# A change to a kernel

A Trainium2 kernel in raw Bass. Each change is traced through the code before it is run; then its result is given, and at the end why.

## The inputs

From the reference program:

~~~python
D_MODEL = 1024
BATCH = 1
SEQ = 512
DEPTH = 1
GRID_W = 64
CTX_LEN = 256
H_RET = 4
RET_DK = 128
RET_DV = 128
RET_W = H_RET * RET_DV
H_GDN = 4
GDN_DK = 128
GDN_DV = 128
GDN_W = H_GDN * GDN_DV
SHORT_CONV = 3
CHUNK = 128
ROPE_BASE = 10000.0
N_STATE = 2 * RET_W + 2 * GDN_W + 4 * H_GDN
N_QUERY = 2 * RET_W + 2 * GDN_W + 2 * D_MODEL
N_IN = N_STATE + N_QUERY
N_EXPERTS = 64
TOP_K = 8
N_GROUPS = 8
TOPK_GROUPS = 4
D_EXPERT = 256
D_SHARED = 256
ROUTED_SCALE = 2.5
EXPERT_BLOCK = 128
EPS = 1e-6
D_MIX = D_MODEL
CONV_CH = D_MIX // 2
CONV_WIDTH = 31
N_HEADS = 8
HEAD_DIM = (D_MIX - CONV_CH) // N_HEADS
ATTN_W = N_HEADS * HEAD_DIM
NA_ROWS = 8
NA_COLS = 16
QB_W = 16
KB_W = 32
N_EXPERTS_2 = 16
D_EXPERT_2 = 2048
EC_FACTOR = 2
N_MOD = 6
NEG_INF = -1e30
W_IN_COLS = 2 * CONV_CH + 3 * ATTN_W
_drawn_inputs = setup_inputs
def setup_inputs(seed=0):
    out = dict(first_inputs(seed))
    for name, value in second_inputs(seed + 1).items():
        if name != "x":
            out[name + "_2"] = value
    return out
def setup_inputs(seed=0):
    import zlib
    import numpy as np
    out = dict(_drawn_inputs(seed))
    spreads = {}
    factors = {'norm_mix_post': 3.65,
     'norm_ffn_post': 5.486,
     'ret_gn_w': 4.362,
     'gdn_norm_w': 4.1,
     'ctx_2': 3.268,
     'b_mod_2': 4.5,
     'norm_mix_g_2': 8.0,
     'conv_b_2': 8.0,
     'conv_ln_g_2': 8.0,
     'conv_ln_b_2': 8.0,
     'rpb_2': 8.0,
     'norm_ffn_g_2': 8.0}
    for name, (base, spread) in spreads.items():
        noise = np.random.default_rng([zlib.crc32(name.encode()), seed]).standard_normal(out[name].shape)
        drawn = base * np.exp(spread * noise) if base else spread * noise
        out[name] = jnp.asarray(drawn.astype(out[name].dtype))
    for name, factor in factors.items():
        out[name] = (out[name] * factor).astype(out[name].dtype)
    return out
~~~

## The kernel

This version passes the check below. Parts that the changes do not touch are left out, as marked.

~~~python
from contextlib import ExitStack
import concourse.bass as bass
import numpy as np
from concourse import mybir
ALU = mybir.AluOpType
ACT = mybir.ActivationFunctionType
F32 = mybir.dt.float32
I32 = mybir.dt.int32
U32 = mybir.dt.uint32
AX = mybir.AxisListType.X
EPS = 1e-6
NX, NC = 4, 2
# ... lines 13 to 26 left out
        same = (r64 // (2 * s)) == (c64 // (2 * s))
# ... lines 28 to 51 left out
    cols, at = {}, 0
# ... lines 53 to 55 left out
    return np.concatenate([np.asarray(v, np.float32) for v in t.values()], 1), cols
# ... lines 57 to 61 left out
def band_tables():
    band, row, column = [], [], []
# ... lines 64 to 71 left out
    rows = [grouped(g, 2) for g in range(7)]
    return np.stack([64 * r + c for r, c in rows], 1).astype(np.int32)
CONSTS, CCOLS = mask_tables()
NCONST = CONSTS.shape[1]
class Signal:
    def __init__(self, sem, unit):
        self.sem, self.unit, self.n, self.table, self.total = sem, unit, 0, {}, None
    def up(self, *step):
        self.n += self.unit
        assert self.total is None or self.n <= self.table[step], (step, self.n)
        if self.total is None:
            self.table[step] = self.n
        return self.sem, self.unit
    def at(self, *step):
        return self.sem, self.table[step] if self.total is not None else 0
    def now(self):
        return self.sem, self.n
# ... lines 89 to 105 left out
class Area:
    def __init__(self, arena, lo, hi):
        self.arena, self.at, self.hi = arena, lo, hi
    def __call__(self, n):
        a = self.at
        self.at += n
        assert self.at <= self.hi, (self.at, self.hi)
        return self.arena[:, a:a + n]
def per_row(ap, n, m):
    return ap.rearrange("p (n o) -> p n o", o=1).broadcast_to([128, n, m])
def per_col(ap, n):
    return ap.rearrange("p (o m) -> p o m", o=1).broadcast_to([128, n, ap.shape[1]])
def heads(ap):
    return ap.rearrange("p (h n) -> p h n", h=4)
def hs(h):
    return slice(h * 128, (h + 1) * 128)
class Kernel:
    W = 53100
    def __init__(self, nc, ctx, I, out):
        self.nc, self.I, self.out = nc, I, out
        self.S = Signals(nc, ctx)
        self.arena = ctx.enter_context(nc.sbuf_tensor("arena", [128, self.W], F32))
        self.ps = [ctx.enter_context(nc.psum_tensor(f"b{i}", [128, 512], F32)) for i in range(8)]
        cst = Area(self.arena, 0, self.W)
        self.CT = cst(NCONST)
        self.C = {k: self.CT[:, a:a + n] for k, (a, n) in CCOLS.items()}
        self.ident = self.C["ident"]
        self.C["iota64"] = self.C["iota"][:, 0:64]
        self.X0 = cst.at
        self.X = cst(4096).rearrange("p (t d) -> p t d", t=4)
        self.R0 = cst.at
        self.G1, self.A2, self.S2, self.G2 = cst(1024), cst(1024), cst(1024), cst(1024)
        self.msb = cst(1536).rearrange("p (b n) -> p b n", b=3)
# ... lines 139 to 143 left out
        self.eps = self.tiny(1)
# ... lines 145 to 155 left out
    def tiny(self, n):
        self.small_at += n
        assert self.small_at <= 1024
        return self.small[:, self.small_at - n:self.small_at]
class Norm:
    def __init__(self, K, name, tiles, bufs, trash, ssc, dstT, banks, shared=True):
        self.shared = shared
        self.K, self.name, self.tiles, self.bufs, self.trash = K, name, tiles, bufs, trash
        self.ssc, self.dstT, self.banks = ssc, dstT, banks
        S = K.S
        self.mm, self.dve, self.act, self.pool = S("norm_mm"), S("norm_dve"), S("norm_act"), S("norm_pool")
    def bank(self, i, half):
        return self.K.ps[self.banks[(2 * i + half) % len(self.banks)]]
    def square(self, e, i):
        n, r = self.name, self.ssc[:, i:i + 1]
        e.wait_ge(*self.act.now())
        e.activation(self.trash, self.tiles[i][0], ACT.Square, accum_out=r).then_inc(*self.act.up(n, "sq", i))
        e.wait_ge(*self.act.at(n, "sq", i))
        e.activation(r, r, ACT.Sqrt, bias=self.K.eps, scale=1.0 / 1024).then_inc(*self.act.up(n, "rms", i))
    def scale(self, e, i):
        n, nb, r = self.name, len(self.bufs), self.ssc[:, i:i + 1]
        src, A, _, _ = self.tiles[i]
        e.wait_ge(*self.act.at(n, "rms", i))
        e.reciprocal(r, r).then_inc(*self.dve.up(n, "rms", i))
        e.wait_ge(*self.dve.at(n, "rms", i))
        if i >= nb:
            e.wait_ge(*self.mm.at(n, i - nb, 1))
        e.scalar_tensor_tensor(out=self.bufs[i % nb], in0=src, scalar=r, in1=A, op0=ALU.mult, op1=ALU.mult).then_inc(*self.dve.up(n, "scaled", i))
# ... lines 184 to 186 left out
        e.tensor_tensor(b, b, self.tiles[i][2], ALU.add).then_inc(*(self.pool if self.shared else self.dve).up(n, "row", i))
    def row(self, e, i):
        e.wait_ge(*(self.pool if self.shared else self.dve).at(self.name, "row", i))
    def transpose(self, e, i):
        n, nb, N = self.name, len(self.bufs), len(self.banks)
        self.row(e, i)
        for half in range(2):
            before = 2 * i + half - N
            if before >= 0:
                e.wait_ge(*(self.dve if self.shared and before % 2 else self.act).at(n, *self.last(before % 2), before // 2))
            for q in range(4):
                x = e.transpose(self.bank(i, half)[:, hs(q)], self.bufs[i % nb][:, hs(half * 4 + q)], self.K.ident)
            x.then_inc(*self.mm.up(n, i, half))
    def last(self, half):
        return ("out",) if self.shared or half else ("first",)
    def out_act(self, e, i):
        n, col = self.name, self.tiles[i][3]
        for half in range(1 if self.shared else 2):
            e.wait_ge(*self.mm.at(n, i, half))
            e.activation(self.dstT[:, half * 4:half * 4 + 4, col:col + 128], heads(self.bank(i, half)[:, :]),
                         ACT.Copy).then_inc(*self.act.up(n, *self.last(half), i))
    def out_dve(self, e, i):
        n, col = self.name, self.tiles[i][3]
        e.wait_ge(*self.mm.at(n, i, 1))
        e.tensor_copy(self.dstT[:, 4:8, col:col + 128], heads(self.bank(i, 1)[:, :])).then_inc(*self.dve.up(n, "out", i))
# ... lines 212 to 232 left out
    def out(self, e, i):
        e.wait_ge(*self.act.at(self.name, "out", i))
        if self.shared:
            e.wait_ge(*self.dve.at(self.name, "out", i))
    def done(self, e):
        self.out(e, len(self.tiles) - 1)
class Rows:
    def __init__(self, K, name, rows, gains, banks):
        self.K, self.name, self.rows, self.gains, self.banks = K, name, rows, gains, banks
        S = K.S
        self.mm, self.dve, self.act = S("rows_mm"), S("rows_dve"), S("rows_act")
    def spread(self, e, n):
        N = len(self.banks)
        _, j, sel, _, _ = self.rows[n]
# ... lines 247 to 256 left out
        dst, _, _, gain, _ = self.rows[n]
# ... lines 258 to 262 left out
    def take_dve(self, e, n):
        dst, _, _, gain, plus = self.rows[n]
        if gain is not None:
            for h in range(2):
                cs = slice(h * 512, (h + 1) * 512)
# ... lines 268 to 271 left out
    def done(self, e):
        for n, row in enumerate(self.rows):
            last = all((r[3] is None) != (row[3] is None) for r in self.rows[n + 1:])
            if last:
                e.wait_ge(*(self.act if row[3] is None else self.dve).at(self.name, n, 1))
def first_rows(K):
    S, C, I, ps, msb, HT = K.S, K.C, K.I, K.ps, K.msb, K.HT
    rows_at = K.area(K.R0, K.R0 + 4096)
    hb, trash = [rows_at(1024) for _ in range(3)], rows_at(1024)
    low, high = K.area(K.keep1, K.keep1 + 17716), K.area(K.keep1 + 27708)
# ... lines 282 to 287 left out
    mm, dve, act_ = S("first_mm"), S("first_dve"), S("first_act")
    tiles = [K.X[:, i, :] for i in range(4)] + [cx[:, i, :] for i in range(2)]
    K.first = dve
    x_rows = I["x"].rearrange("(t p) d -> p t d", p=128)
    pairs = lambda ap: ap.rearrange("p (n o) -> p n o", o=2)
    def bank(i, half):
        return ps[2 + (2 * i + half) % 6]
# ... lines 295 to 326 left out
    def out_act(e, i):
        e.wait_ge(*mm.at("T", i, 0))
        e.activation(HT[:, 0:4, i * 128:i * 128 + 128], heads(bank(i, 0)[:, :]), ACT.Copy).then_inc(*act_.up("out", i))
    def out_dve(e, i):
        e.wait_ge(*mm.at("T", i, 1))
        e.tensor_copy(HT[:, 4:8, i * 128:i * 128 + 128], heads(bank(i, 1)[:, :])).then_inc(*dve.up("out", i))
# ... lines 333 to 348 left out
            e.tensor_copy(msb[r, 0, :], ps[0][r, :]).then_inc(*dve.up("row", g))
# ... lines 350 to 393 left out
def projections(K):
    S, C, I, ps, HT = K.S, K.C, K.I, K.ps, K.HT
    ar = K.area(K.keep1)
    K.FM = FM = ar(12 * 772).rearrange("p (b n) -> p b n", b=12)
    K.RK = RK = ar(3072).rearrange("p (t n) -> p t n", t=6)
    K.RV = RV = ar(3072).rearrange("p (t n) -> p t n", t=6)
    K.RQ = RQ = ar(2048).rearrange("p (t n) -> p t n", t=4)
    GABf = ar(96)
    K.GAB = GABf.rearrange("p (t n) -> p t n", t=6)
    K.keep2 = ar.at
# ... lines 404 to 410 left out
    K.lg, K.alog, K.dtb = lgs[:, 0:8], lgs[:, 8:16], lgs[:, 16:24]
    came_w = [S.dma("win0"), S.dma("win1")]
    came_ab, came_cw, came_lg = S.dma("wab"), S.dma("convw"), S.dma("decays")
    mm, dve, act_, pool_ = S("proj_mm"), S("proj_dve"), S("proj_act"), S("proj_pool")
    K.proj_act, K.proj_dve, K.proj_pool, K.came_lg = act_, dve, pool_, came_lg
    SC = 128.0 ** -0.5
    groups = []
# ... lines 418 to 425 left out
    for ci, (kind, M, tiles) in enumerate((("rk", RK, 6), ("rv", RV, 6)), 4):
        groups += [(kind, ci, M[:, t, :], t, "A") for t in range(tiles)]
    of = lambda ci: [i for i, g in enumerate(groups) if g[1] == ci]
# ... lines 429 to 440 left out
        for i, (kind, ci, dst, where, _) in enumerate(groups):
# ... lines 442 to 471 left out
    def take_act(e, i):
        e.wait_ge(*mm.at(i))
        e.activation(groups[i][2], ps[i % 8][:, 0:width(i)], ACT.Copy,
                     scale=SC if groups[i][0] == "rk" else 1.0).then_inc(*act_.up("out", i))
# ... lines 476 to 518 left out
    K.wrq, K.came_wrq = wr[0], came_w[0]
    K.rope_k = Rope(K, "k", RK)
    K.rope_q = Rope(K, "q", RQ)
    return pe, dve_, act, pool, sp
class Rope:
    def __init__(self, K, name, M):
        C, S = K.C, K.S
# ... lines 526 to 537 left out
        e.tensor_tensor(self.t1, u[2], u[1], ALU.subtract).then_inc(*v.up(n, "first"))
        e.tensor_tensor(self.t2, self.t2, u[0], ALU.add).then_inc(*v.up(n, "done"))
# ... lines 540 to 544 left out
class ModRows:
    def __init__(self, K, mring, mres):
        S, I = K.S, K.I
        self.K, self.mring = K, mring
# ... lines 549 to 554 left out
        self.mm, self.dve = S("modrow_mm"), S("modrow_dve")
# ... lines 556 to 564 left out
        _, bm, _, b, dst = self.blocks[j]
# ... lines 566 to 576 left out
        _, _, _, b, dst = self.blocks[j]
# ... lines 578 to 597 left out
def by_heads(K):
    S, FM, ps = K.S, K.FM, K.ps
    ar = K.area(K.keep2)
    ar(128), ar(36)
    K.KT = KT = ar(3072).rearrange("p (h n) -> p h n", h=4)
    K.QT = QT = ar(2048).rearrange("p (h n) -> p h n", h=4)
    K.KM = KM = ar(3072).rearrange("p (t n) -> p t n", t=6)
    K.VM = VM = ar(3072).rearrange("p (t n) -> p t n", t=6)
    K.keep3 = ar.at
# ... lines 607 to 609 left out
    SC = 128.0 ** -0.5
    mm, dve, act_, pool_ = S("heads_mm"), S("heads_dve"), S("heads_act"), S("heads_pool")
    K.heads_mm, K.heads_dve, K.heads_act, K.heads_pool = mm, dve, act_, pool_
    col = lambda t: 1 + 128 * t if t < 4 else 515 + 128 * (t - 4)
    groups = [("v", t) for t in range(6)] + [("k", t) for t in range(6)] + [("q", t) for t in range(4)]
# ... lines 615 to 692 left out
        for name, M, tiles, last in (("k", KM, 6, 11), ("q", GQ, 4, 15)):
# ... lines 694 to 709 left out
def retention(K):
    S, C, ps = K.S, K.C, K.ps
# ... lines 712 to 722 left out
    K.keep4 = ar.at
    ra = K.area(K.R0, K.R0 + 4096)
    K.RO = RO = ra(2048).rearrange("p (t n) -> p t n", t=4)
    K.GO = ra(2048).rearrange("p (t n) -> p t n", t=4)
# ... lines 727 to 729 left out
    K.LA = LA = K.tiny(48).rearrange("p (t n) -> p t n", t=6)
    K.BE = BE = K.tiny(48).rearrange("p (t n) -> p t n", t=6)
# ... lines 732 to 734 left out
    mm, dve, act_, pool_ = S("ret_mm"), S("ret_dve"), S("ret_act"), S("ret_pool")
    K.ret = (mm, dve, act_, pool_)
    orders = ((4, 5, 0, 1, 2, 3), (5, 4, 3, 2, 1, 0))
    T = [("kt", t) for t in range(6)] + [("qt", t) for t in range(4)]
    groups = T + [("scan", s, d) for s in range(5) for d in range(2)]
    groups += [("sc", 0), ("sc", 1), ("o", 0), ("sc", 2), ("o", 1), ("sc", 3), ("o", 2), ("o", 3)]
    bank = {g: ps[i % 7] for i, g in enumerate(groups)}
# ... lines 742 to 795 left out
        e.activation(CD, lg, ACT.Exp, scale=128.0).then_inc(*act_.up("cd"))
# ... lines 797 to 805 left out
        e.activation(w1, w1, ACT.Exp, scale=-1.0).then_inc(*act_.up("exp"))
# ... lines 807 to 815 left out
        e.tensor_tensor(DT, DT, per_col(C["up"], 4), ALU.mult).then_inc(*dve.up("dt", 0))
# ... lines 817 to 885 left out
def delta_rule(K):
    S, C, ps = K.S, K.C, K.ps
# ... lines 888 to 917 left out
    first = {}
# ... lines 919 to 985 left out
    def pe_small(e, n, u):
        s, d, t = units[n]
        B = sets[n % 3]
        X, XT, P, BT = B["XX"][:, 0:256], B["XX"][:, 256:512], B["A"][:, 0:256], B["BT"]
# ... lines 990 to 1017 left out
    def pe_large(e, n, u):
        s, d, t = units[n]
        B = sets[n % 3]
# ... lines 1021 to 1076 left out
    def act_small(e, n, kind, lv):
        s, d, t = units[n]
        B = sets[n % 3]
# ... lines 1080 to 1088 left out
    def act_large(e, n, ph):
        s, d, t = units[n]
        B = sets[n % 3]
# ... lines 1092 to 1125 left out
    def dve_small(e, n, ph):
        s, d, t = units[n]
        B = sets[n % 3]
        XX = B["XX"]
# ... lines 1130 to 1154 left out
    def dve_large(e, n, ph):
        s, d, t = units[n]
        B = sets[n % 3]
# ... lines 1158 to 1214 left out
    def pool_small(e, n, ph):
        s, d, t = units[n]
        B = sets[n % 3]
# ... lines 1218 to 1233 left out
    def pool_large(e, n, ph):
        s, d, t = units[n]
        B = sets[n % 3]
# ... lines 1237 to 1253 left out
def mixer_out(K):
    S, C, I, ps, HT, X = K.S, K.C, K.I, K.ps, K.HT, K.X
# ... lines 1256 to 1511 left out
    def dve_(e):
# ... lines 1513 to 1540 left out
        for t in range(4):
            for c in range(2):
                for kind, at in (("ro", 0), ("go", 1024)):
                    cs = slice(at + c * 512, at + (c + 1) * 512)
                    e.wait_ge(*mm.at(kind, t, c))
                    e.tensor_tensor(GT[:, t, cs], GT[:, t, cs], bank[kind, t, c][:, :], ALU.mult).then_inc(*dve.up(kind, t, c))
                cs = slice(c * 512, (c + 1) * 512)
# ... lines 1548 to 1604 left out
def experts(K):
    S, C, I, ps = K.S, K.C, K.I, K.ps
    H2T = K.H2T
# ... lines 1608 to 1616 left out
    wrt = ar(512).rearrange("p (k n) -> p k n", k=8)
# ... lines 1618 to 1630 left out
    GS, KP, KQ, V8, IX, IXf, RS = ar(32), ar(32), ar(32), ar(32), ar(32), ar(32), ar(4)
    NR, CAPB, D, G1, G2, H, Z = (ar(64) for _ in range(7))
# ... lines 1633 to 1637 left out
    E0, TB, GI, WS = (later(160) for _ in range(4))
# ... lines 1639 to 1926 left out
    def weights(e):
        e.tensor_tensor(tke(TMP), tke(OH), byk(SC_), ALU.mult).then_inc(*dve.up("picked"))
        e.wait_ge(*dve.now())
        e.tensor_reduce(WK, o3(TMP), AX, ALU.add).then_inc(*dve.up("w", 0))
        e.wait_ge(*dve.now())
        e.tensor_reduce(RS, WK.rearrange("p (t k) -> p t k", t=4), AX, ALU.add).then_inc(*dve.up("w", 1))
        e.wait_ge(*dve.now())
        e.reciprocal(RS, RS).then_inc(*dve.up("w", 2))
        e.wait_ge(*dve.now())
        e.tensor_scalar(RS, RS, 2.5, None, ALU.mult).then_inc(*dve.up("w", 3))
        e.wait_ge(*dve.now())
        e.tensor_tensor(WK.rearrange("p (t k) -> p t k", t=4), WK.rearrange("p (t k) -> p t k", t=4), per_row(RS, 4, 8),
                        ALU.mult).then_inc(*dve.up("w", 4))
# ... lines 1940 to 2170 left out
def combine(K):
    S, ps, X = K.S, K.ps, K.X
# ... lines 2173 to 2192 left out
    def act(e):
        begin(e)
        for t in range(4):
# ... lines 2196 to 2200 left out
            e.activation(r, r, ACT.Sqrt, bias=K.eps, scale=1.0 / 1024).then_inc(*act_.up("rms", t))
# ... lines 2202 to 2208 left out
    def square(e, t):
        e.wait_ge(*dve.at("x", t))
        norm_x.square(e, t)
    def total(e, t):
# ... lines 2213 to 2219 left out
        e.tensor_tensor(YB[t], YA[t], K.G2, ALU.mult).then_inc(*dve.up("gained", t))
    def residual(e, t):
        r = ss2[:, 16 + t:17 + t]
        e.wait_ge(*act_.at("rms", t))
        e.reciprocal(r, r).then_inc(*dve.up("rms", t))
        e.wait_ge(*dve.now())
        e.scalar_tensor_tensor(out=X[:, t, :], in0=YB[t], scalar=r, in1=X[:, t, :], op0=ALU.mult, op1=ALU.add).then_inc(*dve.up("x", t))
# ... lines 2227 to 2242 left out
def projections2(K):
# ... lines 2244 to 2259 left out
    none = K.arena[:, none_at:none_at + 256]
    whole = lambda h: K.arena[:, table_at[h]:table_at[h] + 768]
    def bias(h, v):
        a = table_at[h] + 256 * v
# ... lines 2264 to 2270 stand in the diff
    came_pairs, kept_v, K.came_vp = S.dma("convw"), S.dma("wrt"), S.dma("xg0")
    wr = [ar(4096), ar(4096), K.area(K.keep1 + 12504)(4096)]
    came_cw, K.came_ln, came_gain = S.dma("convw2"), S.dma("lnr"), S.dma("gains2")
# ... lines 2274 to 2277 left out
    K.rows_b2 = rows = Rows(K, "block2b", [(K.G1, 2, "selx", None, 0.0), (K.S2, 3, "selx", None, 0.0), (K.G2, 5, "selx", None, 0.0),
# ... lines 2279 to 2284 left out
    number = {g: i for i, g in enumerate(order)}
    by = lambda i: dve if groups[i][0] == "vc" else act_
    def sp(e):
        for ci in range(5):
            if ci == 2:
                norm.done(e)
# ... lines 2291 to 2294 left out
            if ci == 2:
                e.dma_start(cw, I["convw_2"]).then_inc(*came_cw.up())
                e.dma_start(lnc, I["lnc_2"]).then_inc(*K.came_ln.up())
# ... lines 2298 to 2302 left out
        for t in range(4):
            e.wait_ge(*act_.at("out", number["v", t]))
            e.dma_start(K.vd[t * 128:(t + 1) * 128, :], VT[:, t, :]).then_inc(*kept_v.up("values", t))
# ... lines 2306 to 2349 left out
    def out(e, i):
        kind, _, where = groups[i]
        p = ps[i % 8]
        if kind == "vc":
            return
        if (kind, where) in (("v", 2), ("v", 3)):
            for n in range(2 * where - 4, 2 * where - 2):
                rows.take_act(e, n)
        e.wait_ge(*mm.at(i))
        if kind == "sg":
            e.activation(VC[:, where, 15:527], p[:, :], ACT.Sigmoid).then_inc(*act_.up("out", i))
        elif kind == "q":
            e.activation(by_groups(QF[:, where, :]), by_rows(p[:, :]), ACT.Copy, scale=-0.125).then_inc(*act_.up("out", i))
        elif kind == "k":
            e.activation(by_groups(KF[:, where, :]), by_rows(p[:, :]), ACT.Copy).then_inc(*act_.up("out", i))
        else:
            e.activation(VT[:, where, :], p[:, :], ACT.Copy).then_inc(*act_.up("out", i))
# ... lines 2367 to 2415 left out
def attention(K):
# ... lines 2417 to 2426 left out
    low, z_ = K.tiny(32), K.tiny(32)
    m4, v4 = K.tiny(4), K.tiny(4)
# ... lines 2429 to 2496 left out
    def values(e, n):
# ... lines 2498 to 2518 left out
    def act(e):
# ... lines 2520 to 2543 left out
        for b in range(4):
            e.wait_ge(*mm.at("back", b))
            e.activation(YCT[:, b, :], ps[4 + (b + 1) % 4][:, :], ACT.Silu, bias=K.lnc[:, 4 + b:5 + b],
                         scale=K.lnc[:, b:b + 1]).then_inc(*act_.up("yc", b))
        ya(e, 3)
    def take(e, n):
        e.wait_ge(*mm.at("spread", n, 0))
        if n >= 2:
            e.wait_ge(*mm.at("values", n - 2))
        e.activation(PT[n % 2][:, 0, :, :], heads(ps[0][:, :]), ACT.Copy).then_inc(*act_.up("pt", n, 0))
    def ya(e, c):
        if c == 0:
            e.wait_ge(*act_.at("sq", 3))
        e.wait_ge(*mm.at("values", 4 * c + 3))
        e.activation(YAT[:, c, :].rearrange("p (r g c) -> p g r c", r=8, g=8),
                     ps[2 + c % 2][:, :].rearrange("p (g r c) -> p g r c", r=8, g=8), ACT.Copy).then_inc(*act_.up("ya", c))
    def dve_(e):
        for n in range(N + 1):
# ... lines 2562 to 2567 left out
            if n == 0:
                e.wait_ge(*act_.at("ym", 3))
                e.tensor_scalar(m4, m4, -1.0 / 512, None, ALU.mult).then_inc(*dve.up("mean"))
            if n == 7:
                e.wait_ge(*act_.at("std"))
                e.reciprocal(v4, v4).then_inc(*dve.up("rstd"))
            if 8 <= n < 12:
                t = n - 8
                e.wait_ge(*dve.at("rstd"))
                e.tensor_scalar(YM[:, t, :], YM[:, t, :], m4[:, t:t + 1], v4[:, t:t + 1], ALU.add, ALU.mult).then_inc(*dve.up("normed", t))
        for i in range(2):
            spread_out(e, N - 1, i)
    def lowest(e, n):
# ... lines 2581 to 2587 left out
        for i in range(2):
            h = 2 * c + i
            if b == 0:
                e.wait_ge(*proj_dve.at("table", h))
            e.tensor_tensor_reduce(out=halves(SB[n % 3][:, i, :]), in0=halves(score(n, i)[:, :]), in1=K.bias(h, KINDS[b]),
                                   scale=1.0, scalar=3.0e38, op0=ALU.add, op1=ALU.min,
                                   accum_out=low[:, 2 * n + i:2 * n + i + 1]).then_inc(*dve.up("low", n, i))
    def divided(e, n):
        z = z_[:, 2 * n:2 * n + 2]
        e.wait_ge(*act_.at("exp", n, 1))
        e.reciprocal(z, z).then_inc(*dve.up("z", n))
# ... lines 2599 to 2602 left out
    def spread_out(e, n, i):
        e.wait_ge(*mm.at("spread", n, i))
        if n >= 2:
            e.wait_ge(*mm.at("values", n - 2))
# ... lines 2607 to 2613 stand in the diff
    under = K.area(K.keep1 + 16504)
    K.H2Tf, K.H2a, K.wrt2 = under(4096), under(2048), under(128)
    K.after2 = under.at
# ... lines 2617 to 2625 stand in the diff
    groups = [("o", t, c) for t in range(4) for c in range(2)]
    def bank(g):
        return 5 + (2 * g[1] + g[2]) % 3
    def pe(e):
        for i, g in enumerate(groups):
# ... lines 2631 to 2636 left out
            if i == 0:
                e.wait_ge(*K.att[2].at("yc", 3))
            for k in range(4):
# ... lines 2640 to 2688 stand in the diff
    return pe, dve_, act, pool, nothing
def experts2(K):
    S, C, I, ps, X = K.S, K.C, K.I, K.ps, K.X
# ... lines 2692 to 2696 left out
    SIL = ar(1024).rearrange("p (c n) -> p c n", c=2)
# ... lines 2698 to 2702 left out
    XG, XSf = ar(1024), ar(1024)
    XS = XSf.rearrange("p (k n) -> p k n", k=8)
    msbf = K.msb.rearrange("p b n -> p (b n)")
# ... lines 2706 to 2723 stand in the diff
    came_xg = [S.dma("xs0"), S.dma("xs1")]
    sent = S.dma("out")
    mm, dve, act_, pool_ = S("ec_mm"), S("ec_dve"), S("ec_act"), S("ec_pool")
# ... lines 2727 to 2736 left out
    at = {u: i for i, u in enumerate(pieces)}
# ... lines 2738 to 2742 left out
    back_to.update({g: ps[free_banks[i % 7]] for i, g in enumerate(late)})
    reused = {g: late[i - 7] for i, g in enumerate(late) if i >= 7}
    def opened(e):
        all_of(e, *K.mix2)
        K.rows_b2.done(e)
    def rows_out(e):
        for t in range(4):
            e.wait_ge(*norm.pool.at("ffn2", "row", t))
            e.dma_start(K.h2d[t * 128:(t + 1) * 128, :], K.H2[t]).then_inc(*kept.up(t))
        e.dma_start(tokens, I["tokens_2"]).then_inc(*came_gf.up("tokens"))
        e.dma_start(gfin, I["gfin_2"]).then_inc(*came_gf.up("gfin"))
    def sp(e):
        all_of(e, *K.att)
        e.dma_start(K.wrt2, I["w_rt_2"].rearrange("p k n -> p (k n)")).then_inc(*K.came_wr2.up())
        for i, (kind, n, q, *part) in enumerate(pieces):
            if i == 4:
                opened(e)
            if i == 5:
                rows_out(e)
            if i == 7:
                e.wait_ge(*pool_.at("g2h", 1))
            if i == 8:
                e.wait_ge(*mm.at("route", 3))
# ... lines 2766 to 2768 left out
            if part:
                e.dma_start(slots[place][part[0]], weight[:, part[0] * 2048:part[0] * 2048 + 2048]).then_inc(*came[place].up("w", i))
            elif whole[place] is None:
# ... lines 2772 to 2778 stand in the diff
        for t in range(4):
            e.wait_ge(*dve.at("final", t))
            e.dma_start(K.out[0, t * 128:(t + 1) * 128, :], X[:, t, :]).then_inc(*sent.up(t))
        for s in S.by.values():
            if s.total:
                e.wait_ge(*s.end())
    def weights(e, u):
        i = at[u]
        e.wait_ge(*came[i % NR].at("w", i))
# ... lines 2788 to 2797 stand in the diff
            r = slice(64 * o, 64 * o + 64)
            e.matmul(ps[6][r, 0:16], IXf, K.ident[0:16, 0:16], start=True, stop=True, skip_group_check=True)
            e.matmul(ps[6][r, 16:32], TOPV, K.ident[0:16, 0:16], start=True, stop=True, skip_group_check=True)
            x = e.matmul(ps[6][r, 32:40], IXf, eye[:, o, :], start=True, stop=True, skip_group_check=True)
        x.then_inc(*mm.up("columns"))
        e.wait_ge(*dve.at("columns"))
# ... lines 2804 to 2831 left out
    def tokens_T(e, q):
        e.wait_ge(*came_xg[q % 2].at(q))
        for half in range(2):
# ... lines 2835 to 2838 left out
            x.then_inc(*mm.up("tokens", q, half))
    def gate_up(e, n, twos):
        q = n // 2
        e.wait_ge(*act_.at("tokens", q))
        e.wait_ge(*dve.at("tokens", q))
# ... lines 2844 to 2869 left out
    def back(e, n):
        e.wait_ge(*dve.at("st", n))
        e.wait_ge(*dve.at("y", n))
        for t in range(4):
            for hf in range(2):
# ... lines 2875 to 2882 left out
                elif n:
                    e.wait_ge(*dve.at("add", n - 1, 3, hf))
                    if n % 2 == 1:
                        e.wait_ge(*(dve if hf else act_).at("tokens", n // 2))
                else:
                    e.wait_ge(*(dve if hf else act_).at("tokens", 0))
                r = slice(64 * hf, 64 * hf + 64)
# ... lines 2890 to 2898 stand in the diff
                if n:
                    e.wait_ge(*dve.at("hid", n - 1, 1))
                e.wait_ge(*mm.at("piece", ("g", n, 3)))
                for c in range(2):
# ... lines 2903 to 2909 stand in the diff
            e.activation((XG, XSf)[t % 2], X[:, t, :], ACT.Square, accum_out=r).then_inc(*act_.up("sq", t))
            e.wait_ge(*act_.now())
            e.activation(r, r, ACT.Sqrt, bias=K.eps, scale=1.0 / 1024).then_inc(*act_.up("rms", t))
    def tokens_act(e, q):
        if q:
            e.wait_ge(*mm.at("piece", ("u", 2 * q - 1, 3)))
        e.wait_ge(*mm.at("tokens", q, 0))
        e.activation(XS[:, 0:4, :], heads(ps[6][:, :]), ACT.Copy).then_inc(*act_.up("tokens", q))
    def tokens_dve(e, q):
        if q:
            e.wait_ge(*mm.at("piece", ("u", 2 * q - 1, 3)))
        e.wait_ge(*mm.at("tokens", q, 1))
# ... lines 2922 to 2949 stand in the diff
        e.tensor_copy(W16, ps[6][:, 16:32]).then_inc(*dve.up("columns"))
        e.wait_ge(*came_gf.end())
        tokens_dve(e, 0)
        for n in range(17):
# ... lines 2954 to 2961 left out
            if n > 0:
                q = n - 1
                for t in range(4):
                    for hf in range(2):
                        o = X[:, t, hf * 512:(hf + 1) * 512]
# ... lines 2967 to 2976 left out
    def hidden(e, n):
# ... lines 2978 to 2980 left out
        for c in range(2):
            e.wait_ge(*act_.at("silu", n, c))
            e.tensor_tensor(HID[:, c, :], SIL[:, c, :], ps[2 + c][:, :], ALU.mult).then_inc(*dve.up("hid", n, c))
    def weighted(e, q):
        if q >= 2:
            e.wait_ge(*mm.at("back", q - 2, 3, 1))
        else:
            e.wait_ge(*pool_.at("g2h", 1))
        e.tensor_scalar(ST[q % 2], tokens, ID16[:, q:q + 1], W16[:, q:q + 1], ALU.is_equal, ALU.mult).then_inc(*dve.up("st", q))
        e.wait_ge(*mm.at("piece", [u for u in pieces if u[:2] == ("d", q)][-1]))
        e.tensor_tensor(Y2[q % 2], sums[q][:, :], G2h, ALU.mult).then_inc(*dve.up("y", q))
    def final(e, t):
        r = ss2[:, 12 + t:13 + t]
        e.wait_ge(*act_.at("rms", t))
        e.reciprocal(r, r).then_inc(*dve.up("rms", t))
        e.wait_ge(*dve.now())
# ... lines 2997 to 3008 stand in the diff
            if q:
                e.wait_ge(*mm.at("tokens", q - 1, 1))
            e.indirect_dma_start(XG, None, K.h2d, off(IDP.bitcast(U32)[:, q:q + 1])).then_inc(*came_xg[q % 2].up(q))
# ... lines 3012 to 3043 left out
def layouts(i):
    f = lambda k: np.asarray(i[k])
    A = {"consts": CONSTS}
# ... lines 3047 to 3079 left out
    A["w_in"] = A["w_in"].reshape(12, 128, 4096)
    A["w_rt"] = kp(f("w_router")[0])
    A["rbias"] = rows(f("router_bias")[0]).reshape(128, 64)
    def gu(g, u):
        g, u = (m.reshape(-1, 8, 128, 2, 128) for m in (g, u))
        return np.stack([g, u], 4).reshape(-1, 8, 128, 512).transpose(0, 2, 1, 3)
    A["w_gus"] = gu(f("w_sh_gate"), f("w_sh_up"))[0]
    A["w_gu"] = gu(f("w_gate")[0], f("w_up")[0])
    dn = lambda m: m.reshape(-1, 2, 128, 1024).transpose(0, 2, 1, 3)
# ... lines 3089 to 3094 left out
    A["gains_2"] = rows(f("norm_mix_g_2")[0], f("norm_ffn_g_2")[0], f("norm_final_g_2"))
    A["tokens_2"] = np.broadcast_to(np.arange(512, dtype=np.float32), (128, 512))
    A["gfin_2"] = rows(f("norm_final_g_2")).reshape(128, 1024)
    w = f("w_in_2")[0]
# ... lines 3099 to 3105 stand in the diff
    A["pairs_2"] = pair_rows()
    wo = kq(f("w_out_2")[0])
    A["w_out_2"] = np.stack([wo[:, :, :512], wo[:, :, 512:]])
    A["w_rt_2"] = kp(f("w_router_2")[0])
    pieces = lambda m, n: m.reshape(16, 4, n, 128, -1).transpose(0, 1, 3, 2, 4).reshape(16, 4, 128, 4096)
# ... lines 3111 to 3123 left out
~~~

## The check

Each version is built for the chip and then run in the instruction-level simulator with its race detector on. The run must end, and the outputs must be finite and agree with the reference within bounds. A version can fail by a data race, a semaphore race, a deadlock, NaN or inf, wrong values, a read of memory that it has not written, or a refusal by the build. The simulator fills memory that was never written with NaN and refuses most reads of bytes that still belong to an earlier tile.

## Change 1, to the kernel above

~~~diff
--- before.py
+++ after.py
@@ -2264,7 +2264,7 @@
         m = (none_at - a) // 256
         return K.arena[:, a:none_at + 256].rearrange("p (a n) -> p a n", n=256)[:, 0:m + 1:m, :]
     K.bias = bias
-    K.lnc = lnc = K.tiny(8)
+    K.lnc = lnc = K.tiny(16)
     K.VP = [VT[:, g, :] for g in range(4)] + [gain[:, 0:512], gain[:, 512:1024], K.arena[:, K.keep5 + 11264:K.keep5 + 11776]]
     came_r, came_m = [S.dma(f"rpb{i}") for i in range(4)], S.dma("gnw")
     pairs = K.tiny(7).bitcast(I32)
@@ -2607,7 +2607,7 @@
         e.tensor_copy(PT[n % 2][:, i, :, :], heads(ps[i][:, :])).then_inc(*dve.up("pt", n, i))
     return pe, dve_, act, pool, sp
 def mixer_out2(K):
-    S, ps, X = K.S, K.ps, K.X
+    S, ps, X, msb = K.S, K.ps, K.X, K.msb
     YAT, YCT, wo = K.YAT, K.YCT, K.wo
     lsc = K.CY.rearrange("p b n -> p (b n)")
     otmp = [lsc[:, 0:512], lsc[:, 512:1024]]
@@ -2617,9 +2617,20 @@
     K.H2b = K.arena[:, 128:2176]
     K.H2 = [K.H2a[:, 0:1024], K.H2a[:, 1024:2048], K.H2b[:, 0:1024], K.H2b[:, 1024:2048]]
     H2T, wrt = K.H2Tf.rearrange("p (k n) -> p k n", k=8), K.wrt2.rearrange("p (k n) -> p k n", k=8)
+    WA, WS = (under(128).rearrange("p (k n) -> p k n", k=8) for _ in range(2))
+    AE = under(512)[0:16, :]
+    LOWV, LOWr, LOWf, PICK = (under(64)[0:16, :] for _ in range(4))
+    used = Area(K.arena, 2176, NCONST)
+    K.G2h = G2h = used(512)
+    AF, EXf = (used(64).rearrange("p (t n) -> p t n", t=4) for _ in range(2))
+    TOPV, IXr, IXf = used(64)[0:16, :], used(64)[0:16, :], used(64)[0:16, :]
+    K.TOPV, K.IXf = TOPV, IXf
+    a2c, s2c, wsum, c16 = K.tiny(8), K.tiny(8), K.tiny(16), K.tiny(16)
+    m4, v4, spare = K.tiny(4), K.tiny(4), [K.tiny(1) for _ in range(2)]
+    per_n = lambda ap: ap.rearrange("p (k o) -> p k o", o=1).broadcast_to([128, 8, 16])
     K.came_wr2 = S.dma("wrt2")
     mm, dve, act_ = S("out2_mm"), S("out2_dve"), S("out2_act")
-    route_mm = S("ec_mm")
+    ec_mm, ec_dve, ec_act, ec_pool = S("ec_mm"), S("ec_dve"), S("ec_act"), S("ec_pool")
     K.mix2 = (mm, dve, act_)
     K.norm_f = norm = Norm(K, "ffn2", [(X[:, t, :], K.A2, K.S2, t * 128) for t in range(4)], K.H2, lsc[:, 1024:2048],
                            K.ss2[:, 8:12], H2T, range(4))
@@ -2640,49 +2651,181 @@
                 e.matmul(p[:, :], YCT[:, k, hs(t)], wo[c][:, k, :], start=(k == 0), stop=False)
             if i == 0:
                 e.wait_ge(*K.att[2].at("ya", 3))
+            if t and c == 0:
+                turn(e, t - 1)
             for k in range(4):
                 x = e.matmul(p[:, :], YAT[:, k, hs(t)], wo[c][:, 4 + k, :], start=False, stop=(k == 3))
             x.then_inc(*mm.up(*g))
-            if g[1]:
-                if g[2]:
-                    norm.transpose(e, g[1] - 1)
-                elif g[1] > 1:
-                    route(e, g[1] - 2)
-        route(e, 2)
-        norm.transpose(e, 3)
+            if i == 0:
+                columns(e)
+            if i == 1:
+                e.wait_ge(*dve.at("wsum"))
+                e.matmul(ps[4][:, 96:112], K.C["ones"], wsum, start=True, stop=True, skip_group_check=True).then_inc(*mm.up("c16"))
+            if t and c == 0:
+                route(e, t - 1)
+            if g == ("o", 2, 1):
+                affinity_T(e, 0)
+        turn(e, 3)
         route(e, 3)
+        affinity_T(e, 1)
+    def columns(e):
+        for j in (4, 3):
+            for k in range(8):
+                g, b = (2 * j + k // 4) % 4, (2 * j + k // 4) // 4
+                r, at = slice(32 * g, 32 * g + 2), 2 * (k % 4)
+                x = e.matmul(ps[g][:, at:at + 2], msb[r, b, hs(k % 4)], K.ident[r, 32 * g:32 * g + 2], start=True, stop=True,
+                             skip_group_check=True)
+        x.then_inc(*mm.up("columns"))
+    def turn(e, t):
+        e.wait_ge(*dve.at("x", t, 1))
+        for half in range(2):
+            if t >= 2:
+                e.wait_ge(*(dve if half else act_).at("turned", t - 2))
+            for q in range(4):
+                x = e.transpose(ps[(2 * t + half) % 4][:, hs(q)], X[:, t, hs(4 * half + q)], K.ident)
+            x.then_inc(*mm.up("turn", t, half))
     def route(e, t):
-        norm.out(e, t)
-        if t == 0:
-            e.wait_ge(*K.came_wr2.at())
+        e.wait_ge(*act_.at("turned", t))
+        e.wait_ge(*dve.at("turned", t))
         for k in range(8):
-            x = e.matmul(ps[4][:, t * 16:t * 16 + 16], H2T[:, k, hs(t)], wrt[:, k, :], start=(k == 0), stop=(k == 7))
-        x.then_inc(*route_mm.up("route", t))
+            x = e.matmul(ps[4][:, t * 16:t * 16 + 16], H2T[:, k, hs(t)], WA[:, k, :], start=(k == 0), stop=(k == 7), skip_group_check=True)
+        x.then_inc(*ec_mm.up("route", t))
+    def affinity_T(e, h):
+        e.wait_ge(*ec_dve.at("aff", h))
+        if h:
+            e.wait_ge(*ec_dve.at("affT", 0))
+        for t in range(2):
+            x = e.transpose(ps[4][0:16, 256 + 128 * t:384 + 128 * t], AF[:, 2 * h + t, :], K.ident)
+        x.then_inc(*ec_mm.up("affT", h))
     def act(e):
         all_of(e, *K.att)
-        for t in range(4):
+        for t in range(3):
             e.wait_ge(*dve.at("x", t, 1))
             norm.square(e, t)
-            if t:
-                norm.out_act(e, t - 1)
-        norm.out_act(e, 3)
+            turned_act(e, t)
+            if t == 1:
+                exponential(e, 0)
+                e.activation(spare[0], K.eps, ACT.Sqrt, bias=K.eps, scale=1.0).then_inc(*act_.up("table", 0))
+        turned_act(e, 3)
+        norm.square(e, 3)
+        e.activation(spare[1], K.eps, ACT.Exp).then_inc(*act_.up("table", 1))
+        exponential(e, 1)
+    def turned_act(e, t):
+        e.wait_ge(*mm.at("turn", t, 0))
+        e.activation(H2T[:, 0:4, hs(t)], heads(ps[2 * t % 4][:, :]), ACT.Copy).then_inc(*act_.up("turned", t))
+    def turned_dve(e, t):
+        e.wait_ge(*mm.at("turn", t, 1))
+        e.tensor_copy(H2T[:, 4:8, hs(t)], heads(ps[(2 * t + 1) % 4][:, :])).then_inc(*dve.up("turned", t))
+    def exponential(e, h):
+        z = EXf[:, 2 * h:2 * h + 2, :]
+        e.wait_ge(*ec_dve.at("shifted", h))
+        e.activation(z, z, ACT.Exp).then_inc(*ec_act.up("exp", h))
+    def residual(e, t, c):
+        g, cs = ("o", t, c), slice(c * 512, (c + 1) * 512)
+        e.wait_ge(*mm.at(*g))
+        e.tensor_tensor(otmp[c], ps[bank(g)][:, :], K.G1[:, cs], ALU.mult).then_inc(*dve.up(*g))
+        e.wait_ge(*dve.now())
+        e.tensor_tensor(X[:, t, cs], X[:, t, cs], otmp[c], ALU.add).then_inc(*dve.up("x", t, c))
+    def weights(e):
+        e.wait_ge(*mm.at("columns"))
+        for h in range(2):
+            ks, first = slice(4 * h, 4 * h + 4), lambda bank: bank[:, 0:8].rearrange("p (k o) -> p k o", o=2)[:, :, 0]
+            e.scalar_tensor_tensor(out=a2c[:, ks], in0=first(ps[h]), scalar=1.0, in1=K.lnc[:, 8 + 4 * h:12 + 4 * h],
+                                   op0=ALU.add, op1=ALU.mult).then_inc(*dve.up("a2c", h))
+            e.tensor_copy(s2c[:, ks], first(ps[2 + h])).then_inc(*dve.up("s2c", h))
+        e.wait_ge(*K.came_wr2.at())
+        e.wait_ge(*dve.at("s2c", 1))
+        e.tensor_tensor(WA, wrt, per_n(a2c), ALU.mult).then_inc(*dve.up("wa"))
+        e.tensor_tensor(WS, wrt, per_n(s2c), ALU.mult).then_inc(*dve.up("ws"))
+        e.wait_ge(*dve.at("ws"))
+        e.tensor_reduce(wsum, WS.rearrange("p k n -> p n k"), AX, ALU.add).then_inc(*dve.up("wsum"))
+    def shifted(e, h):
+        z, m = EXf[:, 2 * h:2 * h + 2, :], m4[:, 2 * h:2 * h + 2]
+        e.wait_ge(*ec_mm.at("route", 2 * h + 1))
+        for t in (2 * h, 2 * h + 1):
+            e.scalar_tensor_tensor(out=EXf[:, t, :], in0=ps[4][:, t * 16:t * 16 + 16], scalar=norm.ssc[:, t:t + 1], in1=c16,
+                                   op0=ALU.mult, op1=ALU.add).then_inc(*ec_dve.up("logits", t))
+        e.wait_ge(*ec_dve.now())
+        e.tensor_reduce(m, z, AX, ALU.max).then_inc(*ec_dve.up("top", h))
+        e.wait_ge(*ec_dve.now())
+        e.tensor_tensor(z, z, per_row(m, 2, 16), ALU.subtract).then_inc(*ec_dve.up("shifted", h))
+    def affinity(e, h):
+        z, v = EXf[:, 2 * h:2 * h + 2, :], v4[:, 2 * h:2 * h + 2]
+        e.wait_ge(*ec_act.at("exp", h))
+        e.tensor_reduce(v, z, AX, ALU.add).then_inc(*ec_dve.up("z", h))
+        e.wait_ge(*ec_dve.now())
+        e.reciprocal(v, v).then_inc(*ec_dve.up("rz", h))
+        e.wait_ge(*ec_dve.now())
+        e.tensor_tensor(AF[:, 2 * h:2 * h + 2, :], z, per_row(v, 2, 16), ALU.mult).then_inc(*ec_dve.up("aff", h))
+    def affinity_rows(e, h):
+        e.wait_ge(*ec_mm.at("affT", h))
+        e.tensor_copy(AE[:, 256 * h:256 * h + 256], ps[4][0:16, 256:512]).then_inc(*ec_dve.up("affT", h))
+    def best(e, h, rounds):
+        rows = AE[:, 256 * h:256 * h + 256]
+        for i in rounds:
+            top, ix = ((TOPV, IXr), (LOWV, LOWr))[h]
+            top, ix = top[:, 8 * i:8 * i + 8], ix.bitcast(U32)[:, 8 * i:8 * i + 8]
+            e.wait_ge(*ec_dve.now())
+            e.max(top, rows).then_inc(*ec_dve.up("best", h, i))
+            e.wait_ge(*ec_dve.now())
+            e.max_index(ix, top, rows).then_inc(*ec_dve.up("index", h, i))
+            e.match_replace(rows, top, rows, -1.0).then_inc(*ec_dve.up("struck", h, i))
+    def merged(e):
+        e.wait_ge(*ec_dve.now())
+        e.tensor_copy(LOWf, LOWr.bitcast(U32)).then_inc(*ec_dve.up("low"))
+        e.tensor_tensor(PICK, TOPV, LOWV[:, ::-1], ALU.is_ge).then_inc(*ec_dve.up("pick"))
+        e.wait_ge(*ec_dve.now())
+        e.tensor_tensor(TOPV, TOPV, LOWV[:, ::-1], ALU.max).then_inc(*ec_dve.up("values"))
+        e.tensor_scalar(LOWf, LOWf, 256.0, None, ALU.add).then_inc(*ec_dve.up("tokens"))
+        e.wait_ge(*ec_dve.now())
+        e.tensor_tensor(IXf, IXf, LOWf[:, ::-1], ALU.subtract).then_inc(*ec_dve.up("apart"))
+        e.wait_ge(*ec_dve.now())
+        e.tensor_tensor(IXf, IXf, PICK, ALU.mult).then_inc(*ec_dve.up("picked"))
+        e.wait_ge(*ec_dve.now())
+        e.tensor_tensor(IXf, IXf, LOWf[:, ::-1], ALU.add).then_inc(*ec_dve.up("indices"))
     def dve_(e):
         all_of(e, *K.att)
         K.rows_b2.done(e)
-        for g in groups:
-            _, t, c = g
-            cs = slice(c * 512, (c + 1) * 512)
-            e.wait_ge(*mm.at(*g))
-            e.tensor_tensor(otmp[c], ps[bank(g)][:, :], K.G1[:, cs], ALU.mult).then_inc(*dve.up(*g))
-            e.wait_ge(*dve.now())
-            e.tensor_tensor(X[:, t, cs], X[:, t, cs], otmp[c], ALU.add).then_inc(*dve.up("x", t, c))
-            if c:
-                norm.scale(e, t)
-                if t:
-                    norm.out_dve(e, t - 1)
-        norm.out_dve(e, 3)
+        residual(e, 0, 0)
+        weights(e)
+        residual(e, 0, 1)
+        norm.scale(e, 0)
+        e.wait_ge(*mm.at("c16"))
+        e.tensor_copy(c16, ps[4][:, 96:112]).then_inc(*dve.up("c16"))
+        for t in (1, 2):
+            turned_dve(e, t - 1)
+            residual(e, t, 0)
+            if t == 2:
+                shifted(e, 0)
+                affinity(e, 0)
+            residual(e, t, 1)
+            norm.scale(e, t)
+        affinity_rows(e, 0)
+        best(e, 0, (0, 1))
+        turned_dve(e, 2)
+        residual(e, 3, 0)
+        best(e, 0, (2, 3))
+        residual(e, 3, 1)
+        best(e, 0, (4,))
+        turned_dve(e, 3)
+        norm.scale(e, 3)
+        best(e, 0, (5,))
+        shifted(e, 1)
+        best(e, 0, (6,))
+        affinity(e, 1)
+        best(e, 0, (7,))
+        e.wait_ge(*ec_dve.now())
+        e.tensor_copy(IXf, IXr.bitcast(U32)).then_inc(*ec_dve.up("high"))
+        affinity_rows(e, 1)
+        best(e, 1, range(8))
+        merged(e)
     def pool(e):
         all_of(e, *K.att)
+        K.rows_b2.done(e)
+        for o in range(2):
+            r = slice(64 * o, 64 * o + 64)
+            e.tensor_copy(G2h[r, :], K.G2[r, o * 512:(o + 1) * 512]).then_inc(*ec_pool.up("g2h", o))
+            e.wait_ge(*ec_pool.now())
         norm.shifts(e)
     def nothing(e):
         pass
@@ -2706,18 +2849,16 @@
     gfin, tokens = msbf[:, 512:1536], msbf[:, 0:512]
     used = Area(K.arena, 128, NCONST)
     used(2048)
-    G2h = used(512)
-    AF, EXf = (used(64).rearrange("p (t n) -> p t n", t=4) for _ in range(2))
-    TOPV, IXr, IXf = used(64)[0:16, :], used(64)[0:16, :], used(64)[0:16, :]
+    G2h = K.G2h
+    TOPV, IXf = K.TOPV, K.IXf
+    used(512 + 128 + 192)
     ID16, W16, IDP = used(16), used(16), used(8)
     late4, rest, rest2 = ar(4096), ar(2048), ar(2048)
     whole = [*slots, late4, None, None, K.arena[:, K.R0:K.R0 + 4096], K.H2Tf]
     slots = [x is not None and (x[:, 0:2048], x[:, 2048:4096]) for x in whole]
     slots[5], slots[6] = (rest, K.H2b), (rest2, K.H2a)
     NR = len(slots)
-    m4, v4 = K.tiny(4), K.tiny(4)
-    spare = [K.tiny(1), K.tiny(1)]
-    AE = SIL[0:16, 0, :]
+    spare = K.tiny(1)
     ss2 = K.ss2
     came_gf, kept = S.dma("late2"), S.dma("h2rows2")
     came = [S.dma(f"ring{i}") for i in range(NR)]
@@ -2772,7 +2913,6 @@
                 e.dma_start(slots[place][0], weight[:, 0:2048]).then_inc(*came[place].up("half", i))
                 if i == 5:
                     all_of(e, kept)
-                    norm.done(e)
                 e.dma_start(slots[place][1], weight[:, 2048:4096]).then_inc(*came[place].up("w", i))
             else:
                 e.dma_start(whole[place], weight).then_inc(*came[place].up("w", i))
@@ -2788,10 +2928,6 @@
         return slots[i % NR]
     def pe(e):
         opened(e)
-        e.wait_ge(*dve.at("aff"))
-        for t in range(4):
-            x = e.transpose(ps[5][0:16, hs(t)], AF[:, t, :], K.ident)
-        x.then_inc(*mm.up("affT"))
         e.wait_ge(*dve.at("indices"))
         eye = K.ident[0:16, 0:16].rearrange("p (q o) -> p o q", o=2)
         for o in range(2):
@@ -2890,9 +3026,6 @@
                 e.matmul(back_to[n, t, hf][:, :], ST[n % 2][r, hs(t)], Y2[n % 2][r, :], start=True, stop=True).then_inc(*mm.up("back", n, t, hf))
     def act(e):
         opened(e)
-        e.activation(spare[0], K.eps, ACT.Exp).then_inc(*act_.up("table", 0))
-        e.wait_ge(*dve.at("shifted"))
-        e.activation(EXf, EXf, ACT.Exp).then_inc(*act_.up("exp"))
         tokens_act(e, 0)
         for n in range(17):
             if n < 16:
@@ -2903,7 +3036,7 @@
                     e.activation(SIL[:, c, :], ps[c][:, :], ACT.Silu).then_inc(*act_.up("silu", n, c))
             if n % 2 and n < 15:
                 tokens_act(e, (n + 1) // 2)
-        e.activation(spare[1], K.eps, ACT.Sqrt, bias=K.eps, scale=1.0 / 1024).then_inc(*act_.up("table", 1))
+        e.activation(spare, K.eps, ACT.Sqrt, bias=K.eps, scale=1.0 / 1024).then_inc(*act_.up("table", 1))
         for t in range(4):
             r = ss2[:, 12 + t:13 + t]
             e.wait_ge(*dve.at("add", 15, t, 1))
@@ -2922,28 +3055,6 @@
         e.tensor_copy(XS[:, 4:8, :], heads(ps[7][:, :])).then_inc(*dve.up("tokens", q))
     def dve_(e):
         opened(e)
-        logits = ps[4][:, 0:64].rearrange("p (t n) -> p t n", t=4)
-        e.wait_ge(*mm.at("route", 3))
-        e.tensor_reduce(m4, logits, AX, ALU.max).then_inc(*dve.up("top"))
-        e.wait_ge(*dve.now())
-        e.tensor_tensor(EXf, logits, per_row(m4, 4, 16), ALU.subtract).then_inc(*dve.up("shifted"))
-        e.wait_ge(*act_.at("exp"))
-        e.tensor_reduce(v4, EXf, AX, ALU.add).then_inc(*dve.up("z"))
-        e.wait_ge(*dve.now())
-        e.reciprocal(v4, v4).then_inc(*dve.up("rz"))
-        e.wait_ge(*dve.now())
-        e.tensor_tensor(AF, EXf, per_row(v4, 4, 16), ALU.mult).then_inc(*dve.up("aff"))
-        e.wait_ge(*mm.at("affT"))
-        e.tensor_copy(AE, ps[5][0:16, :]).then_inc(*dve.up("affT"))
-        for i in range(8):
-            top, ix = TOPV[:, 8 * i:8 * i + 8], IXr.bitcast(U32)[:, 8 * i:8 * i + 8]
-            e.wait_ge(*dve.now())
-            e.max(top, AE).then_inc(*dve.up("best", i))
-            e.wait_ge(*dve.now())
-            e.max_index(ix, top, AE).then_inc(*dve.up("index", i))
-            e.match_replace(AE, top, AE, -1.0).then_inc(*dve.up("struck", i))
-        e.wait_ge(*dve.now())
-        e.tensor_copy(IXf, IXr.bitcast(U32)).then_inc(*dve.up("indices"))
         e.wait_ge(*mm.at("columns"))
         e.tensor_copy(IDP.bitcast(I32), ps[6][:, 32:40]).then_inc(*dve.up("pairs"))
         e.tensor_copy(ID16, ps[6][:, 0:16]).then_inc(*dve.up("id16"))
@@ -2997,12 +3108,6 @@
         e.wait_ge(*came_gf.end())
         e.scalar_tensor_tensor(out=X[:, t, :], in0=X[:, t, :], scalar=r, in1=gfin, op0=ALU.mult, op1=ALU.mult).then_inc(*dve.up("final", t))
     def pool(e):
-        opened(e)
-        e.wait_ge(*norm.pool.at("ffn2", "row", 3))
-        for o in range(2):
-            r = slice(64 * o, 64 * o + 64)
-            e.tensor_copy(G2h[r, :], K.G2[r, o * 512:(o + 1) * 512]).then_inc(*pool_.up("g2h", o))
-            e.wait_ge(*pool_.now())
         all_of(e, kept)
         e.wait_ge(*dve.at("pairs"))
         for q in range(8):
@@ -3099,7 +3204,7 @@
     A["w_in_2"] = np.stack([kp(w[:, c * 512:(c + 1) * 512]).reshape(128, 4096) for c in range(5)])
     cw = np.concatenate([f("conv_w_2")[0], f("conv_b_2")[0][None]])
     A["convw_2"] = cw.reshape(32, 4, 128).transpose(2, 1, 0)
-    A["lnc_2"] = np.concatenate([f("conv_ln_g_2")[0], f("conv_ln_b_2")[0]]).reshape(8, 128).T
+    A["lnc_2"] = np.concatenate([f("conv_ln_g_2")[0], f("conv_ln_b_2")[0], f("norm_ffn_g_2")[0]]).reshape(16, 128).T
     band, row, column = band_tables()
     A["rpb_2"] = f("rpb_2")[0][:, row, column].transpose(0, 2, 1, 3).reshape(8, 128, 768)
     A["valid_2"] = band.transpose(1, 0, 2).reshape(128, 768)
~~~

### Trace

1. The diff, in order.
- `K.lnc` grows from 8 to 16 tiny columns.
- `mixer_out2` adds `WA`, `WS`, `AE`, `LOWV`, `LOWr`, `LOWf`, `PICK` on `under`, `G2h`, `AF`, `EXf`, `TOPV`, `IXr`, `IXf` from arena column 2176, and tinies.
- PE: `columns` (banks 0-3), a ones matmul (bank 4, columns 96:112), `turn` (banks 0-3), `route` with `WA` (bank 4), `affinity_T` (bank 4, 256:512).
- ACT, DVE: new orders with `shifted`, `exponential`, `affinity`, `best`, `merged`. Pool: `G2h` comes first.
- `experts2` loses the routing block, `norm.done` and pool's `opened`.
- `lnc_2` gains `norm_ffn_g_2`.

2. `lnc`. 512+512+1024 = 2048 values reshape to (16,128), transposed to 128x16, matching `tiny(16)`. Columns 0-7 keep `conv_ln_g` and `conv_ln_b`, so the `yc` activation reads the same scalars. Column 8+k holds gain 128k+p, which fits `K.lnc[:, 8 + 4 * h:12 + 4 * h]`. The bytes have landed if the `yc` activations waited for them, and DVE starts after `all_of(e, *K.att)`.

3. `columns`. For j=4, 2j+k//4 is 8 or 9: g=0,1, b=2. For j=3 it is 6 or 7: g=2,3, b=1. Each row group 32g writes only bank g, so two row tiles never share a bank. Outputs are pairs at 0,2,4,6, and `first` takes the even member, row 32g. Does row 32g+1 hold data? Its zero weight would not hide a NaN. The printed `msb` write fills slot 0 only and uses a slice `r` whose definition is left out, as is `selx`; the two-row form fits a table of two conditioning rows. No failure is shown.

4. Are banks 0-3 free then? PE has waited for `ya` 3, which waited for `values` 15, which needs both `pt` copies of trip 15. So banks 0 and 1 are read out, and 2 and 3 by `ya`. The `back` banks 4-7 are released by `yc` 3. Closed.

5. Formula. `WA = wrt*a2c`, `a2c=(scale+1)*gain`. Logits are `r*(X.WA)+c16`, with `c16` the ones-sum over partitions of `wsum = sum_k s2*wrt`. That equals routing on r*X*A2+S2. `norm.scale` has turned `ssc` into its reciprocal and waited for it before `shifted` reads it. `c16` is copied, and `e.wait_ge(*dve.now())` in `residual(1,0)` covers it.

6. Overwriting of banks 0-3. `turn(0)` waits `x(0,1)`, a later count of the same `dve` semaphore as `a2c` and `s2c`, so bank 0 and 1 reads are finished; `turn(1)` takes banks 2 and 3 later still. `turn(2)` returns to 0 and 1 after `turned` 0 on ACT and DVE, `turn(3)` to 2 and 3 after `turned` 1. Closed.

7. Bank 4. Could PE write while DVE reads another column, an error according to the Trainium skill's PSUM page?
- `c16` copy against `route(0)`: `dve.at("turned", 0)` counts past it.
- `shifted(0)` against `affinity_T(0)`: PE waits `aff` 0.
- `affinity_rows(0)` against `route(2)`: DVE's `best(0,(0,1))` waits `ec_dve.now()`, including `affT` 0, before `turned_dve(2)` can signal PE.
- `shifted(1)` against `affinity_T(1)`: PE waits `aff` 1. `affinity_rows(1)` against `experts2`: PE waits `indices`.
Each `start=True` clears bits of the bank but no data, and the groups are finished one by one. Closed.

8. Cycles, first trips. PE o00, columns, o01, wait `wsum`. DVE needs only o00, columns and `wrt2` for that. PE i=2 waits `x(0,1)`, which needs o01. ACT squares 0, then takes turn 0; DVE `scale(0)` needs `rms` 0, then `c16`. `route(0)` needs `turned` 0 on both. `scale(1)` needs ACT `square(1)`, after `x(1,1)`.

9. Middle and last. PE (2,0) turns 1 and routes 1 after o20. DVE: `turned` 1, residual(2,0), `shifted(0)`, ACT `exp` 0, `affinity(0)`, then residual(2,1) on o21. PE issues o21 before waiting `aff` 0. ACT reaches `exp` 0 before `square(2)`. Last: `turn(3)` waits `x(3,1)`; ACT takes turn 3 before `square(3)`, DVE takes it before `scale(3)`; `route(3)`, `shifted(1)`, `exp` 1, `aff` 1, `affT` 1 follow. No cycle.

10. Selection. Each half gives a descending top 64. The best 64 of the union are max(A[i], B[63-i]), as `TOPV.max(LOWV[:, ::-1])` computes. `PICK` is formed and waited for before `TOPV` changes. `(IXf - low)*PICK + low` picks the matching token, with 256 added for the upper half. Capacity 2*512/16 is 64. The reversed operand has step -1 in the free dimension, which the Trainium skill's VectorE mode page names as a unit step. `match_replace` follows `max_index` on DVE.

11. Signals. `("tokens",)` and `("tokens", q)` are different keys. `ec_dve`, `ec_act` and `ec_pool` each keep one incrementing engine. `experts2` offsets: 128+2048 = 2176, then 512+128+192 reaches 3008, exactly after `IXf`. The waits on `g2h`, `route` 3 and `row` 3 still have producers. Removing `norm.done` is sound: PE no longer reads `H2` rows, and `all_of(e, kept)` covers the stores.

12. Early `G2h`. Pool writes 2176:2688 after `att` and `rows_b2.done`. PE may still read `C["ones"]` for `c16` then. Does "ones" lie in that range? The column table is left out. If it lay in 128:2176 the later `scale(2)` would be ordered, because DVE waited `c16`. Only that one range would race; nothing printed places it there.

13. Storage past `after2`. The new tiles take 128+128+512+256 = 1024 columns. Where `experts2`'s `ar` starts is left out. `SIL` is also 1024 columns, and its first write needs tokens that depend on `indices`, so that overlap would be ordered. A ring slot there would race with pieces 0-3, but no line shows one. Tiny columns grow by 57 under the 1024 assert; the total cannot be formed.

14. Weighing. No printed line yields a certain fault. The riskiest new access is the shared use of bank 4, closed by `e.wait_ge(*ec_dve.at("aff", h))` and by the waits inside `best` before `turned_dve(2)`. The left-out placement of "ones" and of `ar` keeps a data race possible. The forecast is a pass.

Verdict before the run: it passes the check (chance of passing: 73 in 100).

### Result

The version passed the check. It also gave the right result on a Trainium2 chip.

## Why change 1 passed

A near version failed with a data race:

~~~text
PsumBankConflict: PSUM bank conflict (core 0): PE WRITE(b4) and the earlier PE WRITE(b4) both use PSUM bank 4, partitions 0-31, and nothing orders them: the earlier instruction is PE instruction #6475 and engine PE is only synchronized with PE instructions through #6463. PSUM collision: two Tensor Engine matmuls from different row tiles (stationary operands at SBUF partitions 0 and 32, tiling mode 32x128) write the same PSUM bank quadrant (partitions 0-127 and 0-127) without ordering. The PE array runs different row tiles of one tiling mode concurrently; on trn2 this is NRT error 1004 (PSUM_COLLISION) at 4 or more fp32 columns per matmul and silently wrong sums at 1-2 columns.
[cut]
~~~

From that version to this one:

~~~diff
--- before.py
+++ after.py
@@ -2670,9 +2670,9 @@
         affinity_T(e, 1)
     def columns(e):
-        for m, j in enumerate((4, 3)):
+        for j in (4, 3):
             for k in range(8):
                 g, b = (2 * j + k // 4) % 4, (2 * j + k // 4) // 4
-                r, at = slice(32 * g, 32 * g + 2), 64 + 16 * m + 2 * k
-                x = e.matmul(ps[4][:, at:at + 2], msb[r, b, hs(k % 4)], K.ident[r, 32 * g:32 * g + 2], start=True, stop=True,
+                r, at = slice(32 * g, 32 * g + 2), 2 * (k % 4)
+                x = e.matmul(ps[g][:, at:at + 2], msb[r, b, hs(k % 4)], K.ident[r, 32 * g:32 * g + 2], start=True, stop=True,
                              skip_group_check=True)
         x.then_inc(*mm.up("columns"))
@@ -2729,9 +2729,11 @@
     def weights(e):
         e.wait_ge(*mm.at("columns"))
-        at = ps[4][:, 64:96].rearrange("p (m k o) -> p m k o", m=2, o=2)
-        e.scalar_tensor_tensor(out=a2c, in0=at[:, 0, :, 0], scalar=1.0, in1=K.lnc[:, 8:16], op0=ALU.add, op1=ALU.mult).then_inc(*dve.up("a2c"))
-        e.tensor_copy(s2c, at[:, 1, :, 0]).then_inc(*dve.up("s2c"))
+        for h in range(2):
+            ks, first = slice(4 * h, 4 * h + 4), lambda bank: bank[:, 0:8].rearrange("p (k o) -> p k o", o=2)[:, :, 0]
+            e.scalar_tensor_tensor(out=a2c[:, ks], in0=first(ps[h]), scalar=1.0, in1=K.lnc[:, 8 + 4 * h:12 + 4 * h],
+                                   op0=ALU.add, op1=ALU.mult).then_inc(*dve.up("a2c", h))
+            e.tensor_copy(s2c[:, ks], first(ps[2 + h])).then_inc(*dve.up("s2c", h))
         e.wait_ge(*K.came_wr2.at())
-        e.wait_ge(*dve.at("s2c"))
+        e.wait_ge(*dve.at("s2c", 1))
         e.tensor_tensor(WA, wrt, per_n(a2c), ALU.mult).then_inc(*dve.up("wa"))
         e.tensor_tensor(WS, wrt, per_n(s2c), ALU.mult).then_inc(*dve.up("ws"))
~~~

The easiest place to break is `columns`. Its matmuls take two-row operands at `slice(32 * g, 32 * g + 2)`, so they run on row tiles starting at partitions 0, 32, 64 and 96, with no wait between them. The Trainium skill's PSUM page says two TensorE writes from different row tiles into one bank × quadrant collide, and that software must order them. Disjoint columns do not help.

The near version sent all sixteen matmuls to `ps[4][:, at:at + 2]`. The message reports two PE writes to bank 4 from row tiles at partitions 0 and 32. Likely these are the matmuls on either side of the step from g=0 to g=1, in j=4. By the message, two-column writes would give silently wrong sums on the chip (not run there).

The passing version writes `ps[g][:, at:at + 2]`. For j=4, g is 0 then 1; for j=3, it is 2 then 3. Each bank therefore sees one row tile. `weights` follows, reading `first(ps[h])` and `first(ps[2 + h])`.

Reuse by full-height transposes is held back by `e.wait_ge(*dve.at("x", t, 1))`, a later count than `a2c` and `s2c`. Bank 4 then receives only full-height operands in this function: `ones`, `H2T`, `AF`.

The trace in hindsight. The forecast was right. Step 3 decided it: "Each row group 32g writes only bank g, so two row tiles never share a bank", exactly what the near version lacked. Step 6 closed the reuse of those banks. Step 14 ranked the sharing of bank 4 between DVE and PE as riskiest instead; those waits hold too.

Recounted: 1024 new `under` columns, 57 net tiny columns, offset 3008.

Steps 3 (row 32g+1 of `msb`), 12 (place of `ones`) and 13 (start of `ar`, tiny total) rested on left-out lines. The pass shows that none of them causes a reported failure in this version, without printing the layout.

To carry over. When a change adds matmuls whose operands start at different 32-partition row groups, check that matmuls of different row tiles of one tiling mode with no wait or explicit drain between them write different PSUM banks or different quadrants of a bank; disjoint columns of one bank and quadrant are not enough.
